# A change to a kernel

A Trainium2 kernel in Tile for eight cores. Each change is traced through the code before it is run; then its result is given, and at the end why.

## The inputs

From the reference program:

~~~python
D_MODEL = 2048
BATCH = 1
SEQ = 256
DEPTH = 1
DA_HEADS = 8
DA_HEAD_DIM = 64
DA_V_DIM = 2 * DA_HEAD_DIM
NSA_HEADS = 16
NSA_KV_GROUPS = 4
NSA_HEADS_PER_GROUP = NSA_HEADS // NSA_KV_GROUPS
NSA_HEAD_DIM = 64
CMP_BLOCK = 32
CMP_STRIDE = 16
CMP_HIDDEN = 256
SLC_BLOCK = 64
SLC_TOPK = 16
N_LOCAL_BLOCKS = 2
WINDOW = 512
Q_BLOCK = 128
REL_BUCKETS = 32
REL_MAX_DIST = 128
REL_HEADS = DA_HEADS + NSA_HEADS
PEER_HEADS = 8
PEER_NKEYS = 128
PEER_EXPERTS = PEER_NKEYS * PEER_NKEYS
PEER_KEY_DIM = 128
PEER_TOPK = 16
PEER_CHUNK = 128
DN_ALPHA = (2 * DEPTH) ** 0.25
DN_BETA = (8 * DEPTH) ** -0.25
LN_EPS = 1e-5
NEG = -1e30
FORCE_SCORE = 1e4
DA_QK_W = DA_HEADS * 2 * DA_HEAD_DIM
DA_V_W = DA_HEADS * DA_V_DIM
NSA_Q_W = NSA_HEADS * NSA_HEAD_DIM
NSA_KV_W = NSA_KV_GROUPS * NSA_HEAD_DIM
NSA_GATE_W = 3 * NSA_HEADS
IN_SIZES = (DA_QK_W, DA_QK_W, DA_V_W, NSA_Q_W, NSA_KV_W, NSA_KV_W, NSA_KV_W, NSA_KV_W, NSA_KV_W, NSA_KV_W, NSA_GATE_W, D_MODEL, D_MODEL)
~~~

The reference program's inputs, by name, type and shape, before any split over the cores:

~~~text
x: bfloat16 [1, 256, 2048]
w_in: bfloat16 [1, 2048, 9776]
da_lam_q: bfloat16 [1, 2, 64]
da_lam_k: bfloat16 [1, 2, 64]
da_subln_g: bfloat16 [1, 128]
cmp_pe_k: bfloat16 [1, 32, 64]
cmp_w1_k: bfloat16 [1, 2048, 256]
cmp_w2_k: bfloat16 [1, 256, 64]
cmp_pe_v: bfloat16 [1, 32, 64]
cmp_w1_v: bfloat16 [1, 2048, 256]
cmp_w2_v: bfloat16 [1, 256, 64]
w_branch_da: bfloat16 [1, 1024, 2048]
w_branch_nsa: bfloat16 [1, 1024, 2048]
w_out: bfloat16 [1, 2048, 2048]
ln1_g: bfloat16 [1, 2048]
ln1_b: bfloat16 [1, 2048]
peer_wq: bfloat16 [1, 2048, 1024]
peer_subkey1: bfloat16 [1, 128, 64]
peer_subkey2: bfloat16 [1, 128, 64]
peer_u: bfloat16 [1, 16384, 2048]
peer_v: bfloat16 [1, 16384, 2048]
ln2_g: bfloat16 [1, 2048]
ln2_b: bfloat16 [1, 2048]
rel_bias: bfloat16 [32, 24]
~~~

## The kernel

This version passes the check below. Parts that the changes do not touch are left out, as marked.

~~~python
import numpy as np
import concourse.bass as bass
from concourse import mybir
BF = mybir.dt.bfloat16
F32 = mybir.dt.float32
U32 = mybir.dt.uint32
AF = mybir.ActivationFunctionType
ALU = mybir.AluOpType
AX = mybir.AxisListType
GROUPS = [list(range(8))]
AXES = ("core_a", "core_b", "hbm")
ALPHA = 2.0 ** 0.25
NEG = -1e30
EPS = 1e-5
GC = 2.0 * 0.7978845608028654
def input_shard_spec():
    return {
        "peer_u": (None, AXES, None),
        "peer_v": (None, AXES, None),
        "w_branch_da": (None, None, AXES),
        "w_branch_nsa": (None, None, AXES),
        "w_out": (None, None, AXES),
        "peer_wq": (None, None, AXES),
    }
def _buckets():
    dist = np.arange(256)
    n = dist.astype(np.float32)
    nf = np.maximum(n, np.float32(1))
    large = 16 + (
        np.log(nf / np.float32(16)) / np.float32(np.log(8.0)) * np.float32(16)
    ).astype(np.int32)
    large = np.minimum(large, 31)
    return np.where(dist < 16, dist, large)
def _consts():
    bf = mybir.dt.np(BF)
    c = np.zeros((128, 768), np.float32)
    c[:, 0:128] = np.eye(128)
# ... lines 38 to 41 left out
    for qt in range(2):
# ... lines 43 to 52 left out
    for j in range(383):
        d = 255 - j
        if d >= 0:
            m[bk[d], j] = 1.0
        else:
            m[32, j] = 1.0
    return c.astype(bf), m.astype(bf)
def kernel(tc, ins, outs):
    nc = tc.nc
    V, S, P, T, Q = nc.vector, nc.scalar, nc.gpsimd, nc.tensor, nc.sync
    pid = nc.partition_id()
    pidh = pid // 2
    cst_np, m_np = _consts()
    cst_d = nc.inline_tensor(cst_np, name="cst_tab")
    m_d = nc.inline_tensor(m_np, name="bkt_tab")
    w_in = ins["w_in"][0]
    with tc.sbuf_pool(name="keep", bufs=1) as kp, tc.sbuf_pool(name="ring", bufs=1) as rg:
        NA, NU = 10, 16
        def col(w, c0, n):
            return w[:, bass.ds(c0, n)].rearrange("(k p) c -> p k c", p=128)
        def slot(shape):
            return rg.tile(shape, BF, name="ra", bufs=NA)
        def big(shape):
            return rg.tile(shape, BF, name="big", bufs=5)
        cst = kp.tile([128, 768], BF, name="cst")
        ident = cst[:, 0:128]
        anti = cst[:, 128:256]
        iota = cst[:, 256:384]
        bk = kp.tile([33, 384], BF, name="bk")
        tab = kp.tile([33, 3], BF, name="tab")
        V.memset(tab[32:33, :], NEG)
        xT = big([128, 16, 256])
        V.memset(xT[:, 0, 0:2], 0.0)
        oT = kp.tile([128, 2, 256], BF, name="oT")
        sg = kp.tile([128, 4, 256], BF, name="sg")
        ones = kp.tile([128, 1], BF, name="ones")
        V.memset(ones[:], 1.0)
        avg8 = kp.tile([8, 128], F32, name="avg8")
        V.memset(avg8[:], 1.0 / 2048.0)
        idf = kp.tile([128, 128], F32, name="idf")
        epst = kp.tile([128, 1], F32, name="epst")
        V.memset(epst[:], EPS)
        one = kp.tile([128, 1], F32, name="one")
        V.memset(one[:], 1.0)
        psum = tc.psum_pool(name="psf", bufs=1)
        pq = psum.__enter__()
        class PS:
            NB = {"acc": 2, "log": 2, "wtp": 1, "tp": 1, "ut": 2}
            def tile(self, shape, dt, name):
                return pq.tile(shape, dt, name=name, bufs=self.NB[name])
        pp = PS()
        front = tc.sbuf_pool(name="front", bufs=1)
        fp = front.__enter__()
        S.preload_act_table_set("natural_log_exp_and_others")
        ET = mybir.EngineType
        xn = [slot([128, 2048]) for _ in range(2)]
        lqk = fp.tile([128, 2, 2, 64], BF, name="lqk")
        subg = fp.tile([128, 1], BF, name="subg")
        pen = fp.tile([32, 2, 64], BF, name="pen")
        ldm = tc.manual_schedule(engines={ET.Pool, ET.SP})
        ldm.__enter__()
        warm = kp.tile([128, 512], BF, name="warm")
        V.memset(warm[:], 0.0)
        tabf = fp.tile([32, 24], BF, name="tabf")
        Q.dma_start(out=tabf[:], in_=ins["rel_bias"][:, :])
        S.dma_start(out=bk[:], in_=m_d[:, :])
        S.dma_start(out=xn[1][:], in_=ins["x"][0][128:256, :])
        Q.dma_start(out=cst[:], in_=cst_d[:, :])
        Q.dma_start(out=xn[0][:], in_=ins["x"][0][0:128, :])
        pv = nc.vector.partition_id()
        V.tensor_copy(tab[0:32, 0:1], tabf[:, bass.ds(pv, 1)])
        V.tensor_copy(tab[0:32, 1:3], tabf[:, bass.ds(pv * 2 + 8, 2)])
        bps = pp.tile([3, 384], F32, name="acc")
        T.matmul(bps[:], lhsT=tab[:], rhs=bk[:], start=True, stop=True)
        bsb = fp.tile([3, 384], BF, name="bsb")
        V.tensor_copy(bsb[:], bps[:])
        def keep_warm(ps, n):
            for _ in range(n):
                T.matmul(ps, lhsT=warm[:, 0:ps.shape[0]], rhs=warm[:, 0:ps.shape[1]], start=True, stop=True)
        wps = pp.tile([128, 512], F32, name="acc")
        keep_warm(wps[:], 8)
        vecd = nc.dram_tensor("biasvec", [3, 384], BF, kind="Internal")
        Q.dma_start(out=vecd[:, :], in_=bsb[:])
        V.tensor_copy(idf[:], ident)
        trev = fp.tile([128, 3, 256], BF, name="trev")
        P.dma_start(out=pen[:, 0, :], in_=ins["cmp_pe_k"][0])
        P.dma_start(out=pen[:, 1, :], in_=ins["cmp_pe_v"][0])
        def col_load(out, c0, n):
            Q.dma_start(out=out, in_=col(w_in, c0, n))
        def wl(parts):
            t = slot([128, 16, 128])
            o = 0
            for c0, n in parts:
                col_load(t[:, :, o:o + n], c0, n)
                o += n
            return t
        def kvoff(kind):
            return pidh * 64 + (4096 + 256 * kind)
        w1 = []
        def w1_load():
            l8 = len(w1)
            t = slot([128, 8, 256])
            for i, nm in enumerate(("cmp_w1_k", "cmp_w1_v")):
                Q.dma_start(out=t[64 * i:64 * i + 64],
                            in_=ins[nm][0][l8 * 512:l8 * 512 + 512, :].rearrange("(l d) c -> d l c", d=64))
            w1.append(t)
        wqn = wl([(pid * 128 + 3072, 128)])
        Q.dma_start(out=trev[:], in_=bass.AP(vecd, 0, [[1, 128], [384, 3], [1, 256]]))
        wkk = wl([(kvoff(2), 64), (kvoff(4), 64)])
        wgs = fp.tile([128, 16, 6], BF, name="wgs")
        col_load(wgs[:], pid * 6 + 5632, 6)
        wkv = wl([(kvoff(0), 64), (kvoff(1), 64)])
        wqd = wl([(pid * 128, 128)])
        w1_load()
        w1_load()
        w1_load()
        w1_load()
        wkd = wl([(pid * 128 + 1024, 128)])
        wmg = [[], []]
        wb = [None, None]
        def wmg_load(b):
            for hk in range(2):
                t = slot([128, 8, 256])
                Q.dma_start(out=t[:], in_=w_in[hk * 1024:hk * 1024 + 1024, bass.ds(pid * 256 + (5680 + 2048 * b), 256)]
                            .rearrange("(k p) c -> p k c", p=128))
                wmg[b].append(t)
        wmg_load(1)
        wv = big([128, 16, 256])
        col_load(wv[:, :, 128:192], kvoff(3), 64)
        col_load(wv[:, :, 192:256], kvoff(5), 64)
        col_load(wv[:, :, 0:128], pid * 128 + 2048, 128)
        wmg_load(0)
        for b in (1, 0):
            nm = ("w_branch_da", "w_branch_nsa")[b]
            wb[b] = kp.tile([128, 8, 256], BF, name=nm + "_s")
            Q.dma_start(out=wb[b][:], in_=ins[nm][0].rearrange("(k p) c -> p k c", p=128))
        uns = []
        bulk = []
        def bulk_load(out, in_, after=None):
            h = out.shape[1] // 2
            for s in (slice(0, h), slice(h, 2 * h)):
                ld = Q.dma_start(out=out[:, s], in_=in_[:, s])
                if after is not None:
                    tc.add_manual_dep(ld.ins, after.ins.name, mybir.DependencyInfo(
                        mybir.DependencyClass.Sync, mybir.DependencyReason.DATA), reason="background load")
                    after = None
                if len(bulk) >= 3:
                    tc.add_manual_dep(ld.ins, bulk[-3].ins.name, mybir.DependencyInfo(
                        mybir.DependencyClass.Sync, mybir.DependencyReason.DATA), reason="background load")
                bulk.append(ld)
        def uload(n):
            for _ in range(n):
                e = len(uns)
                un = slot([128, 2048])
                bulk_load(un[:], ins["peer_u"][0][e * 128:(e + 1) * 128, :])
                uns.append(un)
        uload(3)
        wo = kp.tile([128, 16, 256], BF, name="wo")
        for hk in range(2):
            bulk_load(wo[:, hk * 8:hk * 8 + 8, :],
                      ins["w_out"][0][hk * 1024:hk * 1024 + 1024, :].rearrange("(k p) c -> p k c", p=128))
        wq = kp.tile([128, 16, 128], BF, name="wq")
        uload(2)
        bulk_load(wq[:], ins["peer_wq"][0].rearrange("(k p) c -> p k c", p=128))
        uload(5)
        w2k = fp.tile([128, 2, 64], BF, name="w2k")
        P.dma_start(out=w2k[:], in_=ins["cmp_w2_k"][0].rearrange("(k p) d -> p k d", p=128))
        w2v = fp.tile([128, 2, 64], BF, name="w2v")
        P.dma_start(out=w2v[:], in_=ins["cmp_w2_v"][0].rearrange("(k p) d -> p k d", p=128))
        P.dma_start(out=lqk[:, 0], in_=ins["da_lam_q"][0:1].to_broadcast([128, 2, 64]))
        P.dma_start(out=lqk[:, 1], in_=ins["da_lam_k"][0:1].to_broadcast([128, 2, 64]))
        P.dma_start(out=subg[:], in_=ins["da_subln_g"][0].rearrange("(p a) -> p a", a=1))
        sk = kp.tile([128, 2, 64], BF, name="sk")
        P.dma_start(out=sk[:, 0, :], in_=ins["peer_subkey1"][0])
        P.dma_start(out=sk[:, 1, :], in_=ins["peer_subkey2"][0])
        lno = kp.tile([128, 2, 2], BF, name="lno")
        P.dma_start(out=lno[:, 0, :], in_=ins["ln1_g"][0][bass.ds(pid * 256, 256)].rearrange("(k p) -> p k", p=128))
        P.dma_start(out=lno[:, 1, :], in_=ins["ln1_b"][0][bass.ds(pid * 256, 256)].rearrange("(k p) -> p k", p=128))
        ln2 = kp.tile([128, 2, 256], BF, name="ln2")
        for i, nm in enumerate(("ln2_g", "ln2_b")):
            P.dma_start(out=ln2[:, i, :], in_=ins[nm][0].rearrange("(q o c) -> q o c", q=8, o=1).to_broadcast([8, 16, 256]))
        subgf = fp.tile([128, 1], F32, name="subgf")
        P.tensor_copy(out=subgf[:], in_=subg[:])
# ... lines 236 to 238 left out
        for tt in range(2):
            for g in range(2):
                tp = pp.tile([128, 8, 128], BF, name="log")
                for k in range(8):
                    kk_ = g * 8 + k
                    T.transpose(tp[:, k, :], xn[tt][:, kk_ * 128:(kk_ + 1) * 128], ident)
                if g == 0:
                    V.tensor_copy(xT[:, g * 8:g * 8 + 8, tt * 128:(tt + 1) * 128], tp[:])
                else:
                    S.copy(xT[:, g * 8:g * 8 + 8, tt * 128:(tt + 1) * 128], tp[:])
        def projT(lhs, w=0, tag="acc"):
            ps = pp.tile([128, 256], F32, name=tag)
            keep_warm(ps[:], w)
            for k in range(16):
                T.matmul(ps[:], lhsT=lhs(k), rhs=xT[:, k, :], start=(k == 0), stop=(k == 15))
            return ps
        def diag(scal, nm):
            d = fp.tile([128, 128], BF, name=nm)
            V.tensor_scalar(out=d[:], in0=ident, scalar1=scal, scalar2=None, op0=ALU.mult)
            return d
        def softmax(ls, nm):
            mxn = fp.tile([128, 2], F32, name="mx" + nm)
            pr = fp.tile([128, 2, 256], BF, name="pr" + nm)
            sm = fp.tile([128, 2], F32, name="sm" + nm)
            for m in range(2):
                nk = ls[m].shape[-1]
                V.tensor_reduce(out=mxn[:, m:m + 1], in_=ls[m], axis=AX.X, op=ALU.max, negate=True)
                S.activation(out=pr[:, m, 0:nk], in_=ls[m], func=AF.Exp,
                             bias=mxn[:, m:m + 1], accum_out=sm[:, m:m + 1])
            return pr, sm
        def logits(nk, qs, q, k, m, tr, tag, w=0):
            lm = pp.tile([128, 256], F32, name=tag)
            keep_warm(lm[:], w)
            T.matmul(lm[:, 0:nk], lhsT=q[64 * m:64 * m + 64, qs], rhs=k[64 * m:64 * m + 64, 0:nk],
                     start=True, stop=False)
            T.matmul(lm[:, 0:nk], lhsT=anti, rhs=trev[:, tr, 256 - nk:256], start=False, stop=True)
            return lm[:, 0:nk]
        def qsl(qt):
            return slice(qt * 128, qt * 128 + 128)
        nlam = fp.tile([128, 1], F32, name="nlam")
        qd = fp.tile([128, 256], BF, name="qd")
        kd = fp.tile([128, 256], BF, name="kd")
        qnf = fp.tile([128, 256], F32, name="qnf")
        qn = fp.tile([128, 256], BF, name="qn")
        qsw = fp.tile([128, 256], BF, name="qsw")
        kk = fp.tile([128, 256], BF, name="kk")
        vn = fp.tile([128, 2, 256], BF, name="vn")
        gsg = fp.tile([128, 2, 6], F32, name="gsg")
        kB = fp.tile([128, 272], BF, name="kB")
        kA = fp.tile([128, 256], BF, name="kA")
        def proj_v(c0, tts=(0, 1)):
            for tt in tts:
                ps = pp.tile([128, 512], F32, name="log" if c0 else "acc")
                ps = ps[:, 0:128]
                for k in range(16):
                    T.matmul(ps, lhsT=xT[:, k, tt * 128:(tt + 1) * 128], rhs=wv[:, k, c0:c0 + 128],
                             start=(k == 0), stop=(k == 15))
                if tt == 0 and c0 == 0:
                    V.tensor_copy(vn[:, tt, c0:c0 + 128], ps)
                else:
                    S.copy(vn[:, tt, c0:c0 + 128], ps)
        def lam():
            lpr = fp.tile([128, 2, 64], F32, name="lpr")
            V.tensor_tensor(out=lpr[:], in0=lqk[:, 0], in1=lqk[:, 1], op=ALU.mult)
            lsm = fp.tile([128, 2], F32, name="lsm")
            V.tensor_reduce(out=lsm[:], in_=lpr[:], axis=AX.X, op=ALU.add)
            S.activation(out=lsm[:], in_=lsm[:], func=AF.Exp)
            V.tensor_tensor(out=nlam[:], in0=lsm[:, 1:2], in1=lsm[:, 0:1], op=ALU.subtract)
            V.tensor_scalar(out=nlam[:], in0=nlam[:], scalar1=-0.2, scalar2=None, op0=ALU.add)
        def da(qt):
            nkb = qt + 1
            nk = 128 * nkb
            qs = qsl(qt)
            pr, rs = softmax([logits(nk, qs, qd, kd, m, 0, ("log", "acc")[qt]) for m in range(2)], f"d{qt}")
            yield
            V.reciprocal(rs[:], rs[:])
            w2_ = fp.tile([128, 1], F32, name=f"w2_{qt}")
            V.tensor_tensor(out=w2_[:], in0=rs[:, 1:2], in1=nlam[:], op=ALU.mult)
            d0 = diag(rs[:, 0:1], f"d0{qt}")
            d1 = diag(w2_[:], f"d1{qt}")
            yield
            wt_ps = pp.tile([128, 2, 128], F32, name="wtp")
            for kb in range(nkb):
                T.matmul(wt_ps[:, kb, :], lhsT=pr[:, 0, kb * 128:kb * 128 + 128], rhs=d0[:], start=True, stop=False)
                T.matmul(wt_ps[:, kb, :], lhsT=pr[:, 1, kb * 128:kb * 128 + 128], rhs=d1[:], start=False, stop=True)
            wt = fp.tile([128, 2, 128], BF, name=f"wt{qt}")
            V.tensor_copy(wt[:, 0:nkb, :], wt_ps[:, 0:nkb, :])
            yield
            o_ps = pp.tile([128, 128], F32, name=("tp", "acc")[qt])
            for kb in range(nkb):
                T.matmul(o_ps[:], lhsT=wt[:, kb, :], rhs=vn[:, kb, 0:128], start=(kb == 0), stop=(kb == nkb - 1))
            junk = fp.tile([128, 128], BF, name="junk")
            ssq = fp.tile([128, 1], F32, name=f"ssq{qt}")
            S.activation(out=junk[:], in_=o_ps[:], func=AF.Square, accum_out=ssq[:])
            S.activation(out=ssq[:], in_=ssq[:], func=AF.Ln, scale=1.0 / 128.0, bias=epst[:])
            S.activation(out=ssq[:], in_=ssq[:], func=AF.Exp, scale=-0.5)
            on = fp.tile([128, 128], BF, name=f"on{qt}")
            V.tensor_scalar(out=on[:], in0=o_ps[:], scalar1=ssq[:], scalar2=0.8, op0=ALU.mult, op1=ALU.mult)
            yield
            ot_ps = pp.tile([128, 128], BF, name=("wtp", "tp")[qt])
            T.transpose(ot_ps[:], on[:], ident)
            V.tensor_scalar(out=oT[:, 0, qs], in0=ot_ps[:], scalar1=subgf[:], scalar2=None, op0=ALU.mult)
            yield
        cm = {}
        def cmp():
            hp = fp.tile([16, 2, 256], F32, name="hp")
            pss = [pp.tile([16, 256], F32, name="ut") for _ in range(2)]
            for l in range(32):
                src = kA if l < 16 else kB
                for i in range(2):
                    T.matmul(pss[i][:], lhsT=src[64 * i:64 * i + 64, l:l + 241:16],
# ... lines 350 to 352 left out
            V.tensor_copy(hp[:, 0, :], pss[0][:])
            S.copy(hp[:, 1, :], pss[1][:])
            yield
            hpw = pp.tile([128, 512], F32, name="tp")
# ... lines 357 to 362 left out
            hx = fp.tile([128, 4, 15], F32, name="hx")
            V.tensor_copy(hx[:], hps[:, :, 0:15])
            hu = fp.tile([128, 4, 15], F32, name="hu")
            V.tensor_tensor(out=hu[:], in0=hx[:], in1=hx[:], op=ALU.mult)
            V.tensor_scalar(out=hu[:], in0=hu[:], scalar1=0.044715, scalar2=1.0, op0=ALU.mult, op1=ALU.add)
            V.tensor_tensor(out=hu[:], in0=hu[:], in1=hx[:], op=ALU.mult)
            V.tensor_scalar(out=hu[:], in0=hu[:], scalar1=-50.0, scalar2=None, op0=ALU.max)
            S.activation(out=hu[:], in_=hu[:], func=AF.Exp, scale=-GC)
# ... lines 371 to 373 left out
            hTk = fp.tile([128, 2, 15], F32, name="hTk")
            V.tensor_tensor(out=hTk[:], in0=hu[:, 0:2], in1=hx[:, 0:2], op=ALU.mult)
            hTv = fp.tile([128, 2, 15], BF, name="hTv")
            V.tensor_tensor(out=hTv[:], in0=hu[:, 2:4], in1=hx[:, 2:4], op=ALU.mult)
            yield
            kps = pp.tile([128, 16], F32, name="tp")
# ... lines 380 to 382 left out
            kcc = fp.tile([128, 16], F32, name="kcc")
            V.tensor_copy(kcc[:, 0:15], kps[:, 0:15])
            vps = pp.tile([15, 64], F32, name="wtp")
            for j in range(2):
                T.matmul(vps[:], lhsT=hTv[:, j, :], rhs=w2v[:, j, :], start=(j == 0), stop=(j == 1))
            vcc = fp.tile([15, 64], BF, name="vcc")
            S.copy(vcc[:], vps[:])
            cm["k"], cm["v"] = kcc, vcc
            yield
            lcps = [pp.tile([128, 2, 16], F32, name=nm) for nm in ("wtp", "tp")]
            for qt in range(2):
                for i in range(2):
                    T.matmul(lcps[i][:, qt, 0:15], lhsT=qnf[64 * i:64 * i + 64, qsl(qt)],
                             rhs=kcc[64 * i:64 * i + 64, 0:15], start=True, stop=True)
            lcs = fp.tile([128, 2, 2, 15], F32, name="lcs")
# ... lines 398 to 400 left out
            cmx = fp.tile([128, 4], F32, name="cmx")
            lv = lcs[:].rearrange("p a b c -> p (a b) c")
            V.tensor_reduce(out=cmx[:], in_=lv, axis=AX.X, op=ALU.max)
            V.tensor_tensor(out=lv, in0=lv, in1=cmx[:].unsqueeze(2).to_broadcast([128, 4, 15]), op=ALU.subtract)
            S.activation(out=lv, in_=lv, func=AF.Exp)
            yield
            pcb = fp.tile([128, 4, 16], BF, name="pcb")
            for qt in range(2):
                V.tensor_tensor(out=pcb[:, 2 * qt:2 * qt + 2, 0:15], in0=lcs[:, qt],
                                in1=cst[:, 416 + 16 * qt:416 + 16 * qt + 15].unsqueeze(1).to_broadcast([128, 2, 15]),
                                op=ALU.mult)
            csm = fp.tile([128, 4], F32, name="csm")
            V.tensor_reduce(out=csm[:], in_=pcb[:, :, 0:15], axis=AX.X, op=ALU.add)
            V.tensor_scalar(out=csm[:], in0=csm[:], scalar1=1e-30, scalar2=None, op0=ALU.max)
            V.reciprocal(csm[:], csm[:])
            V.tensor_tensor(out=csm[:].rearrange("p (a b) -> p a b", a=2), in0=csm[:].rearrange("p (a b) -> p a b", a=2),
                            in1=gsg[:, :, 0::3], op=ALU.mult)
            dcs = [diag(csm[:, g:g + 1], f"dc{g}") for g in range(4)]
            yield
            cps = pp.tile([16, 4, 128], F32, name="wtp")
            for g in range(4):
                T.matmul(cps[0:15, g, :], lhsT=pcb[:, g, 0:15], rhs=dcs[g][:], start=True, stop=True)
            pct = fp.tile([16, 4, 128], BF, name="pct")
            S.copy(pct[0:15], cps[0:15])
            cm["p"] = pct
            yield
        pts = [fp.tile([128, 2, 2, 2, 128], BF, name=f"pt{qt}") for qt in range(2)]
        def nsa(qt, i):
            nkb = qt + 1
            nk = 128 * nkb
            pr, rs = softmax([logits(nk, qsl(qt), qn if b == i else qsw, kk, b, 1 + i, ("log", "acc")[i], 4 - 4 * min(qt + i + b, 1)) for b in range(2)], f"n{i}{qt}")
            yield
            V.reciprocal(rs[:], rs[:])
            V.tensor_tensor(out=rs[:], in0=rs[:], in1=gsg[:, qt, 3 * i + 1:3 * i + 3], op=ALU.mult)
            dbs = [diag(rs[:, b:b + 1], f"db{i}{b}") for b in range(2)]
            yield
            p_ps = pp.tile([128, 2, 2, 128], F32, name="wtp" if i == 0 else "tp")
            for b in range(2):
                for kb in range(nkb):
                    T.matmul(p_ps[:, b, kb, :], lhsT=pr[:, b, kb * 128:kb * 128 + 128], rhs=dbs[b][:],
                             start=True, stop=True)
            if i == 0:
                V.tensor_copy(pts[qt][:, i, :, 0:nkb, :], p_ps[:, :, 0:nkb, :])
            else:
                S.copy(pts[qt][:, i, :, 0:nkb, :], p_ps[:, :, 0:nkb, :])
            yield
        def nsa_out(qt):
            nkb = qt + 1
            on_ps = pp.tile([128, 128], F32, name="ut")
            for i in range(2):
                oo = on_ps[64 * i:64 * i + 64, :]
                for b in range(2):
                    for kb in range(nkb):
                        T.matmul(oo, lhsT=vn[:, kb, 128 + 64 * b:192 + 64 * b], rhs=pts[qt][:, i, b, kb, :],
                                 start=(b == 0 and kb == 0), stop=False)
                T.matmul(oo, lhsT=cm["v"][:], rhs=cm["p"][0:15, 2 * qt + i, :], start=False, stop=True)
            if qt == 0:
                V.tensor_copy(oT[:, 1, qsl(qt)], on_ps[:])
            else:
                S.copy(oT[:, 1, qsl(qt)], on_ps[:])
        gps = {}
        def gate_mm(b, jt, q):
            if q == 0:
                gps[b, jt] = pp.tile([128, 256], F32, name="log" if b == jt else "ut")
            for k in range(4 * q, 4 * q + 4):
                T.matmul(gps[b, jt][:], lhsT=wmg[b][k // 8][:, k % 8, jt * 128:jt * 128 + 128], rhs=xT[:, k, :],
                         start=(k == 0), stop=(k == 15))
        sges = {}
        def gate_cl(b, jt):
            sges[b, jt] = fp.tile([128, 256], F32, name="sge", bufs=4)
            V.tensor_scalar(out=sges[b, jt][:], in0=gps[b, jt][:], scalar1=-80.0, scalar2=None, op0=ALU.max)
        def gate_ev(b, jt):
            sge = sges[b, jt]
            S.activation(out=sge[:], in_=sge[:], func=AF.Exp, scale=-1.0)
            S.activation(out=sge[:], in_=sge[:], func=AF.Ln, bias=one[:])
            S.activation(out=sg[:, b * 2 + jt, :], in_=sge[:], func=AF.Exp, scale=-1.0)
        def allgather(dst, src, repeat, **kw):
            with tc.collective(replica_groups=GROUPS, shared_outs=[dst], sems=1) as cc:
                (sem,) = cc.sems
                inc = cc.remote_dma_broadcast_einops(dst, src, remote_sem=sem, repeat=repeat, **kw)
                cc.wait_inc(sem, inc, acquire=[dst])
        def alltoall(dst, src, rearrange, **kw):
            with tc.collective(replica_groups=GROUPS, shared_outs=[dst], sems=1) as cc:
                (sem,) = cc.sems
                inc = cc.remote_dma_broadcast_einops(dst, src, remote_sem=sem, rearrange=rearrange, **kw)
                cc.wait_inc(sem, inc, acquire=[dst])
        sel16 = fp.tile([16, 16], F32, name="sel16")
        V.tensor_copy(sel16[:], cst[0:16, 464:480])
        w2kf = fp.tile([128, 2, 2, 64], F32, name="w2kf")
        P.tensor_copy(out=w2kf[:, :, 0, :], in_=w2k[:])
        P.tensor_copy(out=w2kf[:, :, 1, :], in_=w2k[:])
        da0, da1, cg = da(0), da(1), cmp()
        n = [[nsa(qt, i) for i in range(2)] for qt in range(2)]
        oall = big([128, 2, 8, 256])
        ps = projT(lambda k: wqn[:, k, :])
        S.activation(out=qn[:], in_=ps[:], func=AF.Copy, scale=0.125)
        V.tensor_scalar(out=qnf[:], in0=ps[:], scalar1=0.125, scalar2=None, op0=ALU.mult)
        ps = pp.tile([128, 256], F32, name="acc")
        keep_warm(ps[:], 4)
        T.matmul(ps[:], lhsT=cst[:, 512:640], rhs=qn[:], start=True, stop=True)
        V.tensor_copy(qsw[:], ps[:])
        pps = pp.tile([128, 32], BF, name="tp")
        T.transpose(pps[:], pen[:].rearrange("p a d -> p (a d)"), ident[0:32, 0:32])
        V.tensor_copy(kA[:, 240:256], pps[:, 0:16])
        V.tensor_copy(kB[:, 256:272], pps[:, 16:32])
        ps = projT(lambda k: wkk[:, k, :], 9)
        S.copy(kk[:], ps[:])
        next(n[0][0])
        ps = pp.tile([128, 2, 8], F32, name="acc")
        for tt in range(2):
            for k in range(16):
                T.matmul(ps[:, tt, 0:6], lhsT=xT[:, k, tt * 128:(tt + 1) * 128], rhs=wgs[:, k, :],
                         start=(k == 0), stop=(k == 15))
        V.tensor_scalar(out=gsg[:], in0=ps[:, :, 0:6], scalar1=-80.0, scalar2=None, op0=ALU.max)
        S.activation(out=gsg[:], in_=gsg[:], func=AF.Exp, scale=-1.0)
        V.tensor_scalar(out=gsg[:], in0=gsg[:], scalar1=1.0, scalar2=None, op0=ALU.add)
        V.reciprocal(gsg[:], gsg[:])
        next(n[0][1])
        next(n[0][0])
        ps = projT(lambda k: wkv[:, k, :], 0, "ut")
        V.tensor_copy(kB[:, 0:256], ps[:])
        S.copy(kA[:, 0:240], ps[:, 0:240])
        next(n[0][0])
        next(n[0][1])
        next(n[1][0])
        next(n[0][1])
        next(n[1][1])
        next(n[1][0])
        ps = projT(lambda k: wqd[:, k, :], 0, "ut")
        V.tensor_scalar(out=qd[:], in0=ps[:], scalar1=0.125, scalar2=None, op0=ALU.mult)
        next(n[1][0])
        next(n[1][1])
        next(cg)
        lam()
        next(n[1][1])
        next(cg)
        next(cg)
        next(cg)
        next(cg)
        next(cg)
        ps = projT(lambda k: wkd[:, k, :])
        S.copy(kd[:], ps[:])
        next(cg)
        gate_mm(1, 0, 0)
        next(da0)
        next(cg)
        next(da1)
        next(da0)
        gate_mm(1, 0, 1)
        next(cg)
        gate_mm(1, 0, 2)
        gate_mm(1, 0, 3)
        next(da0)
        gate_cl(1, 0)
        next(da1)
        proj_v(128)
        next(cg)
        gate_mm(1, 1, 0)
        gate_mm(1, 1, 1)
        next(da1)
        proj_v(0, (0,))
        next(cg)
        proj_v(0, (1,))
        next(da0)
        next(da1)
# ... lines 566 to 585 left out
        bps2 = [pp.tile([128, 2, 256], F32, name="acc") for _ in range(2)]
        def branch(jt, b):
            for c in range(8):
                T.matmul(bps2[jt][:, b, :], lhsT=wb[b][:, c, jt * 128:jt * 128 + 128], rhs=oall[:, b, c, :],
                         start=(c == 0), stop=(c == 7))
        for q in range(4):
# ... lines 592 to 596 left out
        front.__exit__(None, None, None)
        mid = tc.sbuf_pool(name="mid", bufs=1, reuse_waits="tile")
        mp = mid.__enter__()
        uload(6)
        def f2():
            return mp.tile([128, 2, 256], F32, name="f2", bufs=4)
        uTs = []
        def ut(n, both=True, names=("ut",)):
            for _ in range(n):
                e, g = len(uTs) // 2, len(uTs) % 2
                if g == 0:
                    uT = rg.tile([128, 16, 128], BF, name="uT", bufs=NU)
                else:
                    uT = uTs[-1]
                tp = pp.tile([128, 8, 128], BF, name=names[len(uTs) % len(names)])
                for k in range(8):
                    T.transpose(tp[:, k, :], uns[e][:, (g * 8 + k) * 128:(g * 8 + k + 1) * 128], ident)
                if both and g == 0:
                    V.tensor_copy(uT[:, 0:8, :], tp[:])
                else:
                    S.copy(uT[:, g * 8:g * 8 + 8, :], tp[:])
                uTs.append(uT)
        mx = mp.tile([128, 2, 256], BF, name="mx")
        mall = big([128, 8, 2, 256])
        t0 = mp.tile([128, 2, 256], F32, name="t0")
        for jt in range(2):
            V.tensor_tensor(out=t0[:, jt, :], in0=bps2[jt][:, 1, :], in1=sg[:, 2 + jt, :], op=ALU.mult)
        for jt in range(2):
            branch(jt, 0)
            t1 = mp.tile([128, 256], F32, name="t1")
            V.tensor_tensor(out=t1[:], in0=bps2[jt][:, 0, :], in1=sg[:, jt, :], op=ALU.mult)
            V.tensor_tensor(out=mx[:, jt, :], in0=t0[:, jt, :], in1=t1[:], op=ALU.add)
        with tc.collective(replica_groups=GROUPS, shared_outs=[mall[:]], sems=2) as cc:
# ... lines 630 to 633 left out
        lnof = kp.tile([128, 2, 2], F32, name="lnof")
        V.tensor_copy(lnof[:], lno[:])
        xo = f2()
        V.tensor_scalar(out=xo[:], in0=xT[:, bass.ds(pv * 2, 2), :], scalar1=ALPHA, scalar2=None, op0=ALU.mult)
        ut(8, names=("ut", "log"))
        zz = mp.tile([128, 2, 2, 256], BF, name="zz")
        zf = f2()
        zps = [pp.tile([128, 256], F32, name="acc") for _ in range(2)]
        sps = pp.tile([1, 512], F32, name="tp")
# ... lines 643 to 647 left out
        for jt in range(2):
# ... lines 649 to 651 left out
        ut(2, names=("ut", "log"))
        for jt in range(2):
            T.matmul(sps[:], lhsT=ones[:], rhs=zz[:, jt].rearrange("p a t -> p (a t)"), start=(jt == 0), stop=(jt == 1))
        st = mp.tile([1, 512], F32, name="st")
        V.tensor_copy(st[:], sps[:])
        sall = mp.tile([8, 512], F32, name="sall")
        allgather(sall[:], st[:], "R p f -> S (R p) f")
        ut(2, names=("ut", "log"))
        bps = pp.tile([128, 2, 256], F32, name="acc")
        keep_warm(bps[:].rearrange("p a t -> p (a t)"), 4)
        T.matmul(bps[:].rearrange("p a t -> p (a t)"), lhsT=avg8[:], rhs=sall[:], start=True, stop=True)
        var = mp.tile([128, 256], F32, name="var")
        S.activation(out=var[:], in_=bps[:, 0, :], func=AF.Square)
        V.tensor_tensor(out=var[:], in0=bps[:, 1, :], in1=var[:], op=ALU.subtract)
        S.activation(out=var[:], in_=var[:], func=AF.Ln, bias=epst[:])
        S.activation(out=var[:], in_=var[:], func=AF.Exp, scale=-0.5)
        V.tensor_tensor(out=zf[:], in0=zf[:], in1=bps[:, 0:1, :].to_broadcast([128, 2, 256]), op=ALU.subtract)
        hb = mp.tile([128, 2, 256], BF, name="hb")
# ... lines 670 to 679 left out
        skp = pp.tile([128, 128], BF, name="tp")
        T.transpose(skp[:], sk[:].rearrange("p a d -> p (a d)"), ident)
        skT = mp.tile([128, 128], BF, name="skT")
        V.tensor_copy(skT[:], skp[:])
        ut(4, names=("ut", "log"))
        ut(2, names=("wtp", "acc"))
        ut(6, names=("ut", "log"))
        ga = big([128, 16, 256])
        aps = {}
        def um(e, k0=0, k1=16):
            if e % 2 == 0 and k0 == 0:
                aps[e // 2] = pp.tile([128, 2, 256], F32, name=("log", "log", "wtp", "ut", "ut")[e // 2 % 5])
            ps = aps[e // 2]
            for k in range(k0, k1):
                T.matmul(ps[:, e % 2, :], lhsT=uTs[2 * e][:, k, :], rhs=hT[:, k, :], start=(k == 0), stop=(k == 15))
        def gelu(p):
            S.activation(out=ga[:, 2 * p:2 * p + 2, :], in_=aps[p][:], func=AF.Gelu_apprx_tanh)
        qps = pp.tile([128, 256], F32, name="acc")
        for k in range(16):
            T.matmul(qps[:], lhsT=wq[:, k, :], rhs=hT[:, k, :], start=(k == 0), stop=(k == 15))
        qh = mp.tile([128, 256], BF, name="qh")
        qhc = V.tensor_copy(qh[:], qps[:])
        um(0, 0, 5)
        sc = mp.tile([128, 4, 128], F32, name="f2", bufs=4)
        for hf in range(2):
            scp = pp.tile([128, 2, 128], F32, name="acc")
# ... lines 706 to 710 left out
        sc2 = mp.tile([128, 4, 128], F32, name="f2", bufs=4)
        tv = mp.tile([128, 4, 16], F32, name="tv")
        ti = mp.tile([128, 4, 16], U32, name="ti")
        def top16(jobs):
            for vals, vals2, ov, oi in jobs:
                V.max(out=ov[:, 0:8], in_=vals)
            for vals, vals2, ov, oi in jobs:
                V.match_replace(out=vals2, in_to_replace=ov[:, 0:8], in_values=vals, imm_value=-3e38)
            for vals, vals2, ov, oi in jobs:
                V.max(out=ov[:, 8:16], in_=vals2)
            for vals, vals2, ov, oi in jobs:
                V.max_index(out=oi[:, 0:8], in_max=ov[:, 0:8], in_values=vals)
            for vals, vals2, ov, oi in jobs:
                V.max_index(out=oi[:, 8:16], in_max=ov[:, 8:16], in_values=vals2)
# ... lines 725 to 727 left out
        for tt in range(2):
# ... lines 729 to 731 left out
        cv = mp.tile([128, 2, 16], F32, name="cv")
        ci = mp.tile([128, 2, 16], U32, name="ci")
        top16([(cand[:, tt, :], cand2[:, tt, :], cv[:, tt, :], ci[:, tt, :]) for tt in range(2)])
        ncm = mp.tile([128, 2], F32, name="ncm")
        V.tensor_scalar(out=ncm[:], in0=cv[:, :, 0], scalar1=-1.0, scalar2=None, op0=ALU.mult)
        tif = mp.tile([128, 4, 16], F32, name="tif")
        V.tensor_copy(tif[:], ti[:])
        cab = mp.tile([128, 2, 2, 16], U32, name="cab")
        V.tensor_scalar(out=cab[:, 0], in0=ci[:], scalar1=4, scalar2=None, op0=ALU.logical_shift_right)
        V.tensor_scalar(out=cab[:, 1], in0=ci[:], scalar1=15, scalar2=None, op0=ALU.bitwise_and)
        cabf = mp.tile([128, 2, 2, 16], F32, name="cabf")
        V.tensor_copy(cabf[:], cab[:])
        it16 = cst[:, 448:464]
        rt = mp.tile([128, 2, 3, 16], BF, name="rt")
        for hf in range(2):
            eq = mp.tile([128, 2, 16, 16], F32, name="f2", bufs=4)
# ... lines 748 to 764 left out
        ge = mp.tile([128, 2, 16], F32, name="ge")
        gs = mp.tile([128, 2], F32, name="gs")
        for tt in range(2):
# ... lines 768 to 770 left out
        V.tensor_tensor(out=rt[:, :, 2, :], in0=ge[:], in1=gs[:].unsqueeze(2).to_broadcast([128, 2, 16]), op=ALU.mult)
# ... lines 772 to 775 left out
        rtT = mp.tile([48, 8, 2, 16], BF, name="rtT")
        rps = pp.tile([48, 2, 128], BF, name="tp")
        for tt in range(2):
            T.transpose(rps[:, tt, :], rt[:, tt].rearrange("p c k -> p (c k)"), ident)
        V.tensor_copy(rtT[:].rearrange("p s a t -> p a s t"), rps[:].rearrange("p a (s t) -> p a s t", s=8))
        rD = mp.tile([128, 3, 32], BF, name="rD")
# ... lines 782 to 785 left out
        rf = mp.tile([128, 3, 32], F32, name="rf")
# ... lines 787 to 789 left out
        def gbuild(q4):
            a, q2 = q4 // 4, q4 % 4
            gp = pp.tile([128, 4, 128], F32, name="acc")
            for j in range(4):
                t = q4 * 4 + j
                oa = mp.tile([128, 128], BF, name="oa", bufs=6)
                ob = mp.tile([128, 128], BF, name="ob", bufs=6)
# ... lines 797 to 804 left out
        def gmul(a):
            for e4 in range(4):
                o = ga[:, 4 * e4:4 * e4 + 4, 128 * a:128 * a + 128].rearrange("p e (r t) -> p e r t", r=8)
                V.tensor_tensor(out=o, in0=o, in1=Grbuf[:, a, :, 4 * e4:4 * e4 + 4, :].rearrange("p r e t -> p e r t"),
                                op=ALU.mult)
# ... lines 810 to 817 left out
        blk = mp.tile([128, 128], F32, name="blk")
# ... lines 819 to 821 left out
        for e in range(16):
            vt = slot([128, 2048]) if e < NA else rg.tile([128, 2048], BF, name="uT", bufs=NU)
            bulk_load(vt[:], ins["peer_v"][0][e * 128:(e + 1) * 128, :],
                      qhc if e == 0 else None)
            vts.append(vt)
        pbc = tc.psum_pool(name="psb", bufs=1, reuse_waits="tile")
        pb = pbc.__enter__()
        def expert_out(tt, e0, e1, cs=(0, 1, 2, 3)):
            for e in range(e0, e1):
                for c in cs:
                    T.matmul(yps[tt][c][:], lhsT=ga[:, e, tt * 128:tt * 128 + 128],
                             rhs=vts[e][:, c * 512:(c + 1) * 512], start=(e == 0), stop=(e == 15))
        yo = [mp.tile([128, 256], BF, name=f"yo{tt}") for tt in range(2)]
        ybs = [rg.tile([128, 2048], BF, name="uT", bufs=NU) for _ in range(2)]
        def evac(tt, cs):
            for c in cs:
                if c % 2 == 0:
                    V.tensor_copy(ybs[tt][:, c * 512:(c + 1) * 512], yps[tt][c][:])
                elif c == 3 and len(cs) == 1:
                    V.tensor_copy(ybs[tt][:, 1536:1792], yps[tt][3][:, 0:256])
                    S.copy(ybs[tt][:, 1792:2048], yps[tt][3][:, 256:512])
                else:
                    S.copy(ybs[tt][:, c * 512:(c + 1) * 512], yps[tt][c][:])
        def reduce(tt, parts):
            yb = ybs[tt]
            with tc.collective(replica_groups=GROUPS, shared_outs=[yo[tt][parts[0][0] * 32:parts[-1][-1] * 32 + 32, :]],
# ... lines 848 to 850 left out
                for n_, cs in enumerate(parts):
                    src = yb[:, cs[0] * 512:cs[-1] * 512 + 512]
                    dst = yo[tt][cs[0] * 32:cs[-1] * 32 + 32, :]
                    inc = cc.remote_dma_broadcast_einops(dst, src, remote_sem=cc.sems[n_],
                                                         reduce="R (S t) (q c) -> S (q t) c", op=ALU.add,
                                                         sizes={"q": 2 * len(cs), "S": 8})
                    waits.append((cc.sems[n_], inc, dst, src))
                for s_, inc, dst, src in waits:
                    cc.wait_inc(s_, inc, acquire=[dst], acquire_for_writing=[src])
        def norm(tt):
            y = mp.tile([128, 256], F32, name=f"y{tt}")
            sts = mp.tile([128, 2], F32, name=f"sts{tt}")
            jk = mp.tile([128, 256], BF, name="jk")
# ... lines 864 to 866 left out
            mps = pb.tile([128, 2], F32, name=f"y{tt}0")
            T.matmul(mps[:], lhsT=blk[:], rhs=sts[:], start=True, stop=True)
            mm = mp.tile([128, 2], F32, name=f"mm{tt}")
            V.tensor_copy(mm[:], mps[:])
            vr = mp.tile([128, 1], F32, name=f"vr{tt}")
# ... lines 872 to 877 left out
            yf = mp.tile([128, 256], BF, name=f"yf{tt}")
            V.scalar_tensor_tensor(out=yf[:], in0=y[:], scalar=vr[:], in1=ln2[:, 1, :], op0=ALU.mult, op1=ALU.add)
            yall = [rg.tile([128, 1024], BF, name="uT", bufs=NU) for _ in range(2)]
# ... lines 881 to 888 left out
        yps = [[pb.tile([128, 512], F32, name=f"y0{c}") for c in range(4)]]
        expert_out(0, 0, 6)
        hres = f2()
        hq = mp.tile([128, 16, 2, 48], BF, name="hq")
        P.memset(hq[:], 0.0)
        hps2 = pb.tile([128, 2, 256], F32, name="y10")
        V.tensor_copy(hq[:, :, :, 16:32],
                      hT[:].rearrange("p k (a t) -> p k a t", a=2)[:, :, :, bass.ds(pv * 16, 16)])
        for tt in range(2):
# ... lines 898 to 904 left out
        S.activation(out=hres[:], in_=hps2[:], func=AF.Copy, scale=ALPHA)
        expert_out(0, 6, 16)
        yps.append([pb.tile([128, 512], F32, name=f"y1{c}") for c in range(4)])
# ... lines 908 to 923 left out
~~~

## The check

Each version is built for the chip and then run in the instruction-level simulator with its race detector on. The run must end, and the outputs must be finite and agree with the reference within bounds. A version can fail by a data race, a semaphore race, a deadlock, NaN or inf, wrong values, a read of memory that it has not written, or a refusal by the build. The simulator fills memory that was never written with NaN and refuses most reads of bytes that still belong to an earlier tile. Tile gives a tile its slot at its first write; tiles of one tag take their slots in the order in which the code first writes them, while other ready work may be reordered; a deadlock over slots is found when the kernel is built.

## Change 1, to the kernel above

~~~diff
--- before.py
+++ after.py
@@ -73,7 +73,7 @@
         def slot(shape):
             return rg.tile(shape, BF, name="ra", bufs=NA)
         def big(shape):
-            return rg.tile(shape, BF, name="big", bufs=5)
+            return rg.tile(shape, BF, name="big", bufs=4)
         cst = kp.tile([128, 768], BF, name="cst")
         ident = cst[:, 0:128]
         anti = cst[:, 128:256]
@@ -137,57 +137,60 @@
         trev = fp.tile([128, 3, 256], BF, name="trev")
         P.dma_start(out=pen[:, 0, :], in_=ins["cmp_pe_k"][0])
         P.dma_start(out=pen[:, 1, :], in_=ins["cmp_pe_v"][0])
-        def col_load(out, c0, n):
-            Q.dma_start(out=out, in_=col(w_in, c0, n))
-        def wl(parts):
+        bulk = []
+        def hold(ld, n):
+            if len(bulk) >= n:
+                tc.add_manual_dep(ld.ins, bulk[-n].ins.name, mybir.DependencyInfo(
+                    mybir.DependencyClass.Sync, mybir.DependencyReason.DATA), reason="background load")
+            bulk.append(ld)
+        def rows(hk, c0, n):
+            return w_in[hk * 1024:hk * 1024 + 1024, bass.ds(c0, n)].rearrange("(k p) c -> p k c", p=128)
+        def wl(c0, n=3):
             t = slot([128, 16, 128])
-            o = 0
-            for c0, n in parts:
-                col_load(t[:, :, o:o + n], c0, n)
-                o += n
+            for hk in range(2):
+                ld = Q.dma_start(out=t[:, hk * 8:hk * 8 + 8, :], in_=rows(hk, c0, 128))
+                if n:
+                    hold(ld, n)
             return t
-        def kvoff(kind):
-            return pidh * 64 + (4096 + 256 * kind)
+        def wl256(c0, n=3):
+            ts = []
+            for hk in range(2):
+                ts.append(slot([128, 8, 256]))
+                ld = Q.dma_start(out=ts[hk][:], in_=rows(hk, c0, 256))
+                if n:
+                    hold(ld, n)
+            return ts
         w1 = []
         def w1_load():
             l8 = len(w1)
             t = slot([128, 8, 256])
             for i, nm in enumerate(("cmp_w1_k", "cmp_w1_v")):
-                Q.dma_start(out=t[64 * i:64 * i + 64],
-                            in_=ins[nm][0][l8 * 512:l8 * 512 + 512, :].rearrange("(l d) c -> d l c", d=64))
+                hold(Q.dma_start(out=t[64 * i:64 * i + 64],
+                                 in_=ins[nm][0][l8 * 512:l8 * 512 + 512, :].rearrange("(l d) c -> d l c", d=64)), 4)
             w1.append(t)
-        wqn = wl([(pid * 128 + 3072, 128)])
+        wkn = wl256(pid * 256 + 4096, 0)
+        wqn = wl(pid * 128 + 3072, 0)
+        send = slot([64, 8, 256])
+        V.memset(send[:, 0, 0:2], 0.0)
         Q.dma_start(out=trev[:], in_=bass.AP(vecd, 0, [[1, 128], [384, 3], [1, 256]]))
-        wkk = wl([(kvoff(2), 64), (kvoff(4), 64)])
         wgs = fp.tile([128, 16, 6], BF, name="wgs")
-        col_load(wgs[:], pid * 6 + 5632, 6)
-        wkv = wl([(kvoff(0), 64), (kvoff(1), 64)])
-        wqd = wl([(pid * 128, 128)])
+        hold(Q.dma_start(out=wgs[:], in_=col(w_in, pid * 6 + 5632, 6)), 4)
         w1_load()
         w1_load()
         w1_load()
         w1_load()
-        wkd = wl([(pid * 128 + 1024, 128)])
-        wmg = [[], []]
+        wqd = wl(pid * 128)
+        wkd = wl(pid * 128 + 1024)
+        wmg = [None, None]
         wb = [None, None]
-        def wmg_load(b):
-            for hk in range(2):
-                t = slot([128, 8, 256])
-                Q.dma_start(out=t[:], in_=w_in[hk * 1024:hk * 1024 + 1024, bass.ds(pid * 256 + (5680 + 2048 * b), 256)]
-                            .rearrange("(k p) c -> p k c", p=128))
-                wmg[b].append(t)
-        wmg_load(1)
-        wv = big([128, 16, 256])
-        col_load(wv[:, :, 128:192], kvoff(3), 64)
-        col_load(wv[:, :, 192:256], kvoff(5), 64)
-        col_load(wv[:, :, 0:128], pid * 128 + 2048, 128)
-        wmg_load(0)
+        wmg[1] = wl256(pid * 256 + 7728)
+        wv = wl(pid * 128 + 2048)
+        wmg[0] = wl256(pid * 256 + 5680)
         for b in (1, 0):
             nm = ("w_branch_da", "w_branch_nsa")[b]
             wb[b] = kp.tile([128, 8, 256], BF, name=nm + "_s")
-            Q.dma_start(out=wb[b][:], in_=ins[nm][0].rearrange("(k p) c -> p k c", p=128))
+            hold(Q.dma_start(out=wb[b][:], in_=ins[nm][0].rearrange("(k p) c -> p k c", p=128)), 3)
         uns = []
-        bulk = []
         def bulk_load(out, in_, after=None):
             h = out.shape[1] // 2
             for s in (slice(0, h), slice(h, 2 * h)):
@@ -281,7 +284,7 @@
         qnf = fp.tile([128, 256], F32, name="qnf")
         qn = fp.tile([128, 256], BF, name="qn")
         qsw = fp.tile([128, 256], BF, name="qsw")
-        kk = fp.tile([128, 256], BF, name="kk")
+        recv = fp.tile([64, 8, 256], BF, name="recv")
         vn = fp.tile([128, 2, 256], BF, name="vn")
         gsg = fp.tile([128, 2, 6], F32, name="gsg")
         kB = fp.tile([128, 272], BF, name="kB")
@@ -428,7 +431,7 @@
         def nsa(qt, i):
             nkb = qt + 1
             nk = 128 * nkb
-            pr, rs = softmax([logits(nk, qsl(qt), qn if b == i else qsw, kk, b, 1 + i, ("log", "acc")[i], 4 - 4 * min(qt + i + b, 1)) for b in range(2)], f"n{i}{qt}")
+            pr, rs = softmax([logits(nk, qsl(qt), qn if i == 0 else qsw, recv[:, 2 + 2 * b, :], 0, 1 + i, ("log", "acc")[i]) for b in range(2)], f"n{i}{qt}")
             yield
             V.reciprocal(rs[:], rs[:])
             V.tensor_tensor(out=rs[:], in0=rs[:], in1=gsg[:, qt, 3 * i + 1:3 * i + 3], op=ALU.mult)
@@ -492,7 +495,23 @@
         da0, da1, cg = da(0), da(1), cmp()
         n = [[nsa(qt, i) for i in range(2)] for qt in range(2)]
         oall = big([128, 2, 8, 256])
-        ps = projT(lambda k: wqn[:, k, :])
+        kvp = [pp.tile([128, 256], F32, name="acc") for _ in range(2)]
+        for hk in range(2):
+            for jt in range(2):
+                for k in range(8):
+                    T.matmul(kvp[jt][:], lhsT=wkn[hk][:, k, jt * 128:jt * 128 + 128], rhs=xT[:, hk * 8 + k, :],
+                             start=(hk == 0 and k == 0), stop=(hk == 1 and k == 7))
+        for jt in range(2):
+            for h in range(2):
+                g = 2 * jt + h
+                o = send[:, 2 * g:2 * g + 2, :]
+                s = kvp[jt][64 * h:64 * h + 64, :].unsqueeze(1).to_broadcast([64, 2, 256])
+                if h == 0:
+                    V.tensor_copy(o, s)
+                else:
+                    S.copy(o, s)
+        alltoall(recv[:], send[:], "R d S t -> S d R t")
+        ps = projT(lambda k: wqn[:, k, :], 0, "log")
         S.activation(out=qn[:], in_=ps[:], func=AF.Copy, scale=0.125)
         V.tensor_scalar(out=qnf[:], in0=ps[:], scalar1=0.125, scalar2=None, op0=ALU.mult)
         ps = pp.tile([128, 256], F32, name="acc")
@@ -503,9 +522,9 @@
         T.transpose(pps[:], pen[:].rearrange("p a d -> p (a d)"), ident[0:32, 0:32])
         V.tensor_copy(kA[:, 240:256], pps[:, 0:16])
         V.tensor_copy(kB[:, 256:272], pps[:, 16:32])
-        ps = projT(lambda k: wkk[:, k, :], 9)
-        S.copy(kk[:], ps[:])
-        next(n[0][0])
+        for i in range(2):
+            P.tensor_copy(out=kA[64 * i:64 * i + 64, 0:240], in_=recv[:, i, 0:240])
+            P.tensor_copy(out=kB[64 * i:64 * i + 64, 0:256], in_=recv[:, i, :])
         ps = pp.tile([128, 2, 8], F32, name="acc")
         for tt in range(2):
             for k in range(16):
@@ -515,19 +534,19 @@
         S.activation(out=gsg[:], in_=gsg[:], func=AF.Exp, scale=-1.0)
         V.tensor_scalar(out=gsg[:], in0=gsg[:], scalar1=1.0, scalar2=None, op0=ALU.add)
         V.reciprocal(gsg[:], gsg[:])
+        wps = pp.tile([128, 512], F32, name="acc")
+        keep_warm(wps[:], 8)
+        next(n[0][0])
         next(n[0][1])
         next(n[0][0])
-        ps = projT(lambda k: wkv[:, k, :], 0, "ut")
-        V.tensor_copy(kB[:, 0:256], ps[:])
-        S.copy(kA[:, 0:240], ps[:, 0:240])
+        next(cg)
         next(n[0][0])
         next(n[0][1])
         next(n[1][0])
         next(n[0][1])
         next(n[1][1])
         next(n[1][0])
-        ps = projT(lambda k: wqd[:, k, :], 0, "ut")
-        V.tensor_scalar(out=qd[:], in0=ps[:], scalar1=0.125, scalar2=None, op0=ALU.mult)
+        next(cg)
         next(n[1][0])
         next(n[1][1])
         next(cg)
@@ -535,8 +554,13 @@
         next(n[1][1])
         next(cg)
         next(cg)
-        next(cg)
-        next(cg)
+        vps = pp.tile([128, 2, 2, 64], BF, name="acc")
+        for tt in range(2):
+            for b in range(2):
+                T.transpose(vps[:, tt, b, :], recv[:, 3 + 2 * b, tt * 128:tt * 128 + 128], ident[0:64, 0:64])
+        V.tensor_copy(vn[:, :, 128:256], vps[:].rearrange("p a b d -> p a (b d)"))
+        ps = projT(lambda k: wqd[:, k, :])
+        V.tensor_scalar(out=qd[:], in0=ps[:], scalar1=0.125, scalar2=None, op0=ALU.mult)
         next(cg)
         ps = projT(lambda k: wkd[:, k, :])
         S.copy(kd[:], ps[:])
@@ -553,7 +577,6 @@
         next(da0)
         gate_cl(1, 0)
         next(da1)
-        proj_v(128)
         next(cg)
         gate_mm(1, 1, 0)
         gate_mm(1, 1, 1)
~~~

### Trace

1. The diff, in order.
 - `big`: `bufs=5` becomes 4.
 - Loads: `bulk` moves up. `hold`, `rows`, `wl` and `wl256` replace `col_load`, the old `wl`, `kvoff` and `wmg_load`.
 - Tag "ra": `wkk` and `wkv` go; `wkn` (two tiles) and `send` arrive. `wv` moves from "big" to "ra" as `[128, 16, 128]`.
 - `kk` gives way to `recv`, `[64, 8, 256]` BF.
 - `nsa` reads `recv[:, 2 + 2 * b, :]` at partitions 0 to 63, and drops the warm matmuls.
 - New `kvp` matmuls (tag "acc"), four copies into `send`, and an `alltoall`. The `wqn` projection moves to "log".
 - Pool copies fill `kA` and `kB`.
 - `next(cg)` and `next(n[0][0])` move. `vps` transposes replace `proj_v(128)`. `wqd` is projected later.

2. Columns of `wkn`. Core r loads 256 columns from `pid * 256 + 4096`: r=0 gives 4096 and r=5 gives 5376, which are the six K/V kinds of 256 columns each. Do cores 6 and 7 leave the tensor? They read 5632..5887 and 5888..6143. `IN_SIZES` sums to 1024·4 + 256·6 + 48 + 4096 = 9776, so they stay inside; their products are finite and unused. For weights, `rows(hk, ...)` puts row hk·1024 + k·128 + p at `wkn[hk][p, k]`, and the matmul pairs it with `xT[:, hk * 8 + k, :]`. The first trip is hk=0, k=0 and the last is hk=1, k=7 with row block 15. This is consistent.

3. Exchange indexing. `g = 2 * jt + h` takes values 0..3; columns jt·128 + 64h are group g. `send[:, 2 * g:2 * g + 2, :]` is for cores 2g and 2g+1, matching the former `pidh * 64`. All eight destinations are filled. "R d S t -> S d R t" puts source R at `recv[d, R, t]`. So index 0 is the old kind 0, 1 is kind 1, 2 and 4 are the old `kk` halves, and 3 and 5 are the old `wv` halves. `2 + 2 * b` gives 2, 4 and `3 + 2 * b` gives 3, 5. All eight R rows are written, by eight cores.

4. Query halves. Formerly i=0 used `qn[0:64]` and `qsw[64:128]`, both head 0; i=1 used `qsw[0:64]` and `qn[64:128]`, both head 1. Now m is 0 for both b, with `qn[0:64]` for i=0 and `qsw[0:64]` for i=1. Both operands start at partition 0 with K=64. The values match, and the bias matmul still closes each group.

5. `kvp` in PSUM. Each `[128, 256]` F32 tile is 1 KiB, padded to a bank, so the two interleaved groups are in separate banks. The Trainium skill's PSUM page says a first_mm clears the whole bank; `start` is set once per tile, so neither group clears the other. Vector and Scalar both read one tile at h=0 and h=1, in different 32-partition quadrants (0-63 against 64-127), and Tile serializes the same bank besides. The step-0 broadcast is on the source only.

6. Partition shifts. `S.copy` reads PSUM 64..127 and writes SBUF 0..63; `P.tensor_copy` reads `recv` 0..63 and writes `kA[64:128]`. Is the second legal on Pool? Both are contiguous, start at quadrant bounds, and avoid PSUM. The Trainium skill's GPSIMD page says core k serves its own 16 partitions for ordinary compute and does not rule on a shifted output. This remains a small doubt. Between these copies no Pool-to-Pool hazard on shared bytes arises: `recv` is written by DMA and the two Pool writes are to separate tiles or halves. Columns 240..255 of `kA` and 256..271 of `kB` still come from the Vector copies of `pps`, disjoint from the Pool writes.

7. Ring "ra", ten slots of 4 KiB. First writes: two `xn`, `wkn` ×2, `wqn`, `send` (the memset), `w1` ×4, making ten. Then `wqd` and `wkd` can take the `xn` slots after the transposes; `wmg[1]` the `wkn` slots after `kvp`; `wv` the `wqn` slot after the q projection; `wmg[0]` the `send` slot and a `w1` slot; three `un` the next slots. Can SP block something needed for a release? `trev`, `wgs` and all `w1` loads are issued before the first reused slot. `wqd`, `wkd` and `wv` are not needed by `kvp`, q or `alltoall`. No cycle shows, provided the exchange is not queued on SP behind these loads; its issuing queue is inside a helper not printed.

8. Reuse of `send`. `alltoall` waits with `acquire=[dst]` only, while `reduce` adds `acquire_for_writing=[src]`. Could the `wmg[0]` load overwrite `send` while the remote DMA still reads it? Receipt from peers alone would not prove that this core's own reads ended. Tile's release of `send` depends on all accessors, and the remote DMA is an accessor with `send` as its source. If that release covers the DMA's completion, the load waits. How the helper reports its source is not printed, so this stays open as the main risk. The load is also held behind `w1`, `wqd`, `wkd` and `wmg[1]` with `hold`, which makes it late but does not order it.

9. `hold`. It depends on `bulk[-n]`, which is always earlier on the same SP queue: with n=4 the first dependent is the fifth entry, on the first. `bulk_load` continues the same list with `bulk[-3]`. No forward edge exists.

10. Tag "big". Printed tiles lose exactly `wv`, and one slot goes with it. Formerly `xT`, `wv`, `oall`, `mall`, `ga` and any unprinted ones shared five; the remaining tiles now share four, and `oall` is dead after the branch matmuls. Space: −8192 for `big`, +4096 `recv`, −512 `kk` per partition, so it shrinks.

11. Generators. The `next(cg)` calls were 1+5+1+1+1+1+1 = 11; now 2+1+2+1+1+1+1+1+1 = 11. Each `nsa` still gets three, and `gsg` precedes every second stage. `cmp` is partly left out. `nsa` needs nothing from `cmp`, and `cmp` needs `kA`, `kB`, `qnf`, `gsg`, `cst`, `sel16` and weights.

12. "acc" and `vps`. The order is `kvp` ×2, `qsw`, `gsg`, `wps`, n01, n11, `vps`, `wqd`, `wkd`; each is evacuated without needing a later one. `vps` is BF like its input, each transpose goes from `[64, 128]` to `[128, 64]` with `ident[0:64, 0:64]`, unit step and even runs. `vn[:, :, 128:256]` receives b·64+d, which is what `nsa_out` slices. `proj_v(0)` reads `wv[:, k, 0:128]`, exactly the new width. `qd` and `kd` are written before `next(da0)`.

13. Weighing. Indices, groups, yield counts, slots and space agree. The riskiest new access is the reload over `send`; the tile release, which follows every accessor including the remote DMA, is what should order it. Should that not hold, the first fault would be a data race. The forecast is a pass.

Verdict before the run: it passes the check (chance of passing: 66 in 100).

### Result

The version passed the check.

## Why change 1 passed

A near version deadlocked:

~~~text
concourse.bass_interp.DeadlockException: Deadlock detected!
Tile acc_392 (needed by I-393, InstMatmult from kernel.py::131) is waiting for a slot of tag 'acc' (without tag= or offset=, a tile's tag is its name) of pool 'psf' (bufs=2); all of that tag's slots are held by acc_330, acc_331.
Tile ra_205 (needed by I-206, InstDMACopy from kernel.py::159) is waiting for a slot of tag 'ra' (without tag= or offset=, a tile's tag is its name) of pool 'ring' (bufs=10); all of that tag's slots are held by ra_178, ra_181, ra_184, ra_187, ra_190, ra_193, ra_196, ra_198, ra_200, ra_203.
If the tiles on a line above must be live at the same time, raise bufs= for their tag or give some of them another tag.
[cut]
~~~

From that version to this one:

~~~diff
--- before.py
+++ after.py
@@ -171,4 +171,6 @@
         wkn = wl256(pid * 256 + 4096, 0)
         wqn = wl(pid * 128 + 3072, 0)
+        send = slot([64, 8, 256])
+        V.memset(send[:, 0, 0:2], 0.0)
         Q.dma_start(out=trev[:], in_=bass.AP(vecd, 0, [[1, 128], [384, 3], [1, 256]]))
         wgs = fp.tile([128, 16, 6], BF, name="wgs")
@@ -284,5 +286,4 @@
         qsw = fp.tile([128, 256], BF, name="qsw")
         recv = fp.tile([64, 8, 256], BF, name="recv")
-        send = slot([64, 8, 256])
         vn = fp.tile([128, 2, 256], BF, name="vn")
         gsg = fp.tile([128, 2, 6], F32, name="gsg")
~~~

The tightest place is tag "ra": ten slots, given out in the order of first writes. In this version `send = slot([64, 8, 256])` follows `wqn`, and `V.memset(send[:, 0, 0:2], 0.0)` writes it at once. The ten slots therefore go to two `xn`, two `wkn`, `wqn`, `send` and four `w1`, and the copies out of `kvp` need no later slot. The four copies fill all eight `send` blocks, so the partial memset leaves nothing unwritten.

In the near version `send` had no early write. Its first write came with those copies, behind `wqd`, `wkd`, `wmg`, `wv` and ten `un`. The message shows `acc_392` waiting on `acc_330, acc_331`, likely the two `kvp` tiles, and `ra_205` waiting on ten held slots. By id spacing these are likely four `w1`, `wqd`, `wkd`, both `wmg[1]`, `wv` and one `wmg[0]`, all read later than the exchange. So `kvp` waits for `send`, `send` for those slots, and they for Tensor work behind `acc_392`.

The deciding rule, first-write order within a tag, is stated with the check. The printed order of writes applies it and the message is consistent. A deadlock found while building gives no program for a chip.

The trace in hindsight. The forecast was right. Step 7 decided it: it put `send (the memset)` sixth of ten and found no cycle, and it named the memset as the first write of `send`, but it did not say that without the memset `send` would queue behind the later loads, and step 13 ranked the reload over `send` as riskiest instead. Step 6 is false in "the two Pool writes": the loop over `i` makes four, two into `kA` and two into `kB`. Step 12 is false in "each is evacuated" for `wps`: only the warm matmuls write that tile and nothing reads it, so its slot is free after the last of them. The slot counts, the 9776 columns, the eleven `next(cg)` and the byte sums recount correctly.

The pass settles, in the simulator, step 6's shifted Pool copies and step 8's reuse of `send`; neither was run on a chip. Step 8 rested on an unprinted helper, step 10 on unprinted "big" tiles, step 11 on a partly left-out `cmp`.

To carry over. When a change adds a tile to a shared ring tag whose other tiles are prefetched loads, list the first writes in code order and check that the new tile gets its slot before any load whose slot is freed only by work that depends on the new tile. An early small write can fix that place.
